# A change to a kernel

A Trainium2 kernel in Tile. Each change is traced through the code before it is run; then its result is given, and at the end why.

## The inputs

From the reference program:

~~~python
D_MODEL = 1024
BATCH = 1
SEQ = 256
DEPTH = 4
N_MIXERS = 4
HEAD_DIM = 64
RMS_EPS = 1e-6
NEG_INF = -1e30
TINY = 1e-30
Q_BLOCK = 128
A_HEADS = D_MODEL // HEAD_DIM
A_KV_HEADS = A_HEADS // 4
A_GROUP = A_HEADS // A_KV_HEADS
A_CMP_BLOCK = 32
A_CMP_STRIDE = 16
A_CMP_HIDDEN = 4 * HEAD_DIM
A_SEL_BLOCK = 64
A_SEL_TOPK = 16
A_WINDOW = 512
A_Q_BLOCK = 64
A_FORCE_BONUS = 1e3
A_SPLITS = (A_HEADS * HEAD_DIM,) + (A_KV_HEADS * HEAD_DIM,) * 6 + (3 * A_HEADS, D_MODEL)
A_IN = sum(A_SPLITS)
B_HEADS = D_MODEL // (2 * HEAD_DIM)
B_IN = 4 * D_MODEL
C_PATTERNS = ((128, 1), (512, 4), (2048, 16))
C_GROUPS = 3
C_HEADS = 4
C_V_DIM = D_MODEL // C_HEADS
C_Q_BLOCK = 64
C_IN = 2 * C_GROUPS * C_HEADS * HEAD_DIM + 2 * D_MODEL
D_HEADS = D_MODEL // HEAD_DIM
D_IN = 4 * D_MODEL
DEPTH_2 = 1
GRID_W = 64
NA_HEADS = 8
NA_HEAD_DIM = 64
NA_WIN_ROWS_MAX = 8
NA_WIN_COLS = 16
NA_WIDTH = NA_HEADS * NA_HEAD_DIM
MLA_HEADS = 8
MLA_Q_RANK = 256
MLA_KV_RANK = 128
MLA_NOPE_DIM = 64
def setup_inputs(seed=0):
    out = dict(first_inputs(seed))
    for name, value in second_inputs(seed + 1).items():
        if name != "x":
            out[name + "_2"] = value
    return out
def setup_inputs(seed=0):
    import zlib
    import numpy as np
    out = dict(_drawn_inputs(seed))
    spreads = {}
    factors = {'a_cmp_pos_k': 3.764,
     'b_lambda': 3.749,
     'b_sub_gain': 3.378,
     'b_ada_2': 4.562,
     'g_norm1_2': 8.0,
     'w_in_2': 3.036,
     'g_na_q_2': 8.0,
     'g_na_k_2': 8.0,
     'na_rpb_2': 8.0,
     'g_q_lat_2': 8.0,
     'w_uq_2': 8.0,
     'g_kv_lat_2': 8.0,
     'w_ukv_2': 4.933,
     'g_mla_q_2': 8.0,
     'g_mla_k_2': 8.0,
     'w_proj_na_2': 4.07,
     'w_proj_mla_2': 4.943,
     'w_out_2': 3.256,
     'g_norm2_2': 32.714,
     'e_bias_2': 12.843}
    for name, (base, spread) in spreads.items():
        noise = np.random.default_rng([zlib.crc32(name.encode()), seed]).standard_normal(out[name].shape)
        drawn = base * np.exp(spread * noise) if base else spread * noise
        out[name] = jnp.asarray(drawn.astype(out[name].dtype))
    for name, factor in factors.items():
        out[name] = (out[name] * factor).astype(out[name].dtype)
    return out
~~~

## The kernel

This version passes the check below. Parts that the changes do not touch are left out, as marked.

~~~python
import math
from contextlib import ExitStack
import numpy as np
import concourse.bass as bass
import concourse.tile as tile
from concourse import mybir
from concourse._compat import with_exitstack
F32 = mybir.dt.float32
F32R = mybir.dt.float32r
I32 = mybir.dt.int32
BF16 = mybir.dt.bfloat16
AF = mybir.ActivationFunctionType
OP = mybir.AluOpType
# ... lines 14 to 16 left out
S = 256
D = 1024
KT = D // P
EPS = 1e-6
BIG = 1e30
TINY = 1e-30
E = 64
LAM_INIT = 0.8 - 0.6 * math.exp(-0.3)
EXP_SET = "natural_log_exp_and_others"
def cols_chunk(w, cols, k0=0, nk=8):
    c = w[k0 * P:(k0 + nk) * P][:, cols]
    return c.reshape(nk, P, c.shape[1]).transpose(1, 0, 2).reshape(P, -1)
def rng(a, n):
    return np.arange(a, a + n)
ADA = {"bv": 0.5, "bk": 0.5, "bz": 0.5, "cv": 0.5, "ck": 0.5, "cz": 0.5, "cq": 0.4, "dv": 0.4, "dk": 0.4, "dz": 0.4, "dq": 2.0}
def chunk_table():
    t = []
    def add(name, key, cols, k0=0, nk=8):
        t.append((name, key, np.asarray(cols), k0, nk))
    def w_out(key, n):
        for half in range(2):
            for k0 in range(0, n, 4):
                add("out", key, rng(512 * half, 512), k0, 4)
    w = "a_w_in"
    add("vs", w, rng(1792, 256))
    add("vw", w, rng(2304, 256))
    add("kc", w, rng(1024, 256))
    add("vc", w, rng(1280, 256))
    add("ks", w, rng(1536, 256))
    for h in range(2):
        add("w1k", "a_cmp_w1_k", rng(0, 256), 8 * h)
    add("kw", w, rng(2048, 256))
    for h in range(2):
        add("w1v", "a_cmp_w1_v", rng(0, 256), 8 * h)
    add("gl", w, rng(2560, 48))
    for i in range(4):
        add("q", w, rng(256 * i, 256))
        add("z", w, rng(2608 + 256 * i, 256))
    w_out("a_w_out", 8)
    for key, okey in (("b_w_in", "b_w_out"), ("c_w_in", "c_w_out"), ("d_w_in", "d_w_out")):
        if key[0] == "c":
            for i in range(4):
                add("v", key, rng(1536 + 256 * i, 256))
            for i in range(3):
                add("k", key, rng(768 + 256 * i, 256))
            tiles = [(g, hp) for hp in range(2) for g in range(3)]
            for nm, i in (("q", 0), ("q", 1), ("z", 0), ("z", 1), ("q", 2), ("z", 2), ("z", 3)):
                if nm == "q":
                    add(nm, key, np.concatenate([rng(256 * g + 128 * hp, 128) for g, hp in tiles[2 * i:2 * i + 2]]))
                else:
                    add(nm, key, rng(2560 + 256 * i, 256))
        else:
# ... lines 69 to 75 stand in the diff
    for base, nm in ((0, "nq"), (512, "nk"), (1024, "nv")):
        for i in range(2):
            add(nm, w, rng(base + 256 * i, 256))
    for i in range(4):
        add("gate", w, rng(1952 + 256 * i, 256))
    for k0 in (0, 4):
        add("lat", w, rng(1536, 416), k0, 4)
    for i in range(4):
        add("gate", w, rng(2976 + 256 * i, 256))
        if i % 2 == 0:
            for j in range(2):
                add(*(("uq", "w_uq_2", rng(384 * j, 384), 0, 2) if i == 0 else ("ukv", "w_ukv_2", rng(512 * j, 512), 0, 1)))
    for i in range(2):
        add("pna", "w_proj_na_2", rng(512 * i, 512), 0, 4)
    for i in range(2):
        add("pmla", "w_proj_mla_2", rng(512 * i, 512), 0, 4)
    w_out("w_out_2", 8)
    add("router", "w_router_2", rng(0, 64))
    add("sg", "w_sh_gate_2", rng(0, 256))
    add("su", "w_sh_up_2", rng(0, 256))
    add("sd", "w_sh_down_2", rng(0, D), 0, 2)
    ada = [("ada", "w_ada_2", rng(512 * (i // 2), 512), 4 * (i % 2), 4) for i in range(24)]
    r, due = [], 0.0
    for c in t:
        r.append(c)
        due += ADA.get(c[1][0] + c[0], 0)
        while due > 0.999 and ada:
            due -= 1
            r.append(ada.pop(0))
    assert not ada
    t = r
    return t
CHUNKS = chunk_table()
def wkey(key, inputs):
    a = inputs[key]
    return a.reshape(a.shape[-2], a.shape[-1])
def lay_out(inputs):
    x = {}
    g = {k: np.asarray(v) for k, v in inputs.items()}
    x["w_all"] = np.concatenate(
        [cols_chunk(wkey(key, g), cols, k0, nk).ravel() for _, key, cols, k0, nk in CHUNKS])
    eg = g["w_exp_gate_2"][0].reshape(E, 8, P, 256).transpose(0, 2, 1, 3)
    eu = g["w_exp_up_2"][0].reshape(E, 8, P, 256).transpose(0, 2, 1, 3)
    ed = g["w_exp_down_2"][0].reshape(E, 2, P, D).transpose(0, 2, 1, 3)
    x["w_exp"] = np.concatenate([eg.reshape(E, P, 2048), eu.reshape(E, P, 2048), ed.reshape(E, P, 2048)], axis=2)
    x["x"] = g["x"].reshape(2, P, D)
    x["pos"] = np.ascontiguousarray(g["positions_2"].reshape(2, P).T)
    def col(a):
        return a.reshape(-1, P).T
    x["cols"] = np.concatenate([
# ... lines 126 to 188 left out
class Kernel:
# ... lines 190 to 192 left out
    def __init__(self, ctx, tc, ins, out, stop=None):
        self.ctx, self.tc, self.nc = ctx, tc, tc.nc
        self.ins, self.out, self.stop = ins, out, stop
# ... lines 196 to 203 left out
    def take(self, pool, name, *widths):
        t = pool.tile([P, sum(widths)], F32, name=name)
        self.nc.scalar.dma_start(t, self.ins[name])
# ... lines 207 to 220 left out
    def split(self, hi, lo, src):
        self.cut = self.nc.scalar.activation(hi, src, AF.Copy)
        self.nc.vector.tensor_tensor(lo, src, hi.bitcast(F32), OP.subtract)
    def rstd(self, ss, n, scale, tag):
        t = self.sm.tile([P, 3, n], F32, tag="rs" + tag, name="rs" + tag)
        self.nc.vector.tensor_scalar(t[:, 0], ss, -0.5 * scale, -0.5 * EPS, op0=OP.mult, op1=OP.add)
# ... lines 227 to 238 left out
    def silu2(self, out, a):
        self.tanh = self.nc.scalar.activation(out, a, AF.Tanh, scale=0.5)
        self.nc.vector.scalar_tensor_tensor(out, out, 1.0, a, op0=OP.add, op1=OP.mult)
    def stream_init(self):
# ... lines 243 to 245 left out
        for _, key, cols, _, nk in CHUNKS:
# ... lines 247 to 251 left out
    def stream_dma(self):
# ... lines 253 to 255 left out
        name, key, cols, k0, nk = CHUNKS[i]
        n = nk * len(cols)
        t = self.wp.tile([P, self.CH], F32, tag="raw", name=f"raw{i}", bufs=self.NRAW)
        src = self.ins["w_all"][self.offs[i]:self.offs[i] + P * n].rearrange("(p n) -> p n", p=P)
# ... lines 260 to 263 left out
    def stream_split(self):
# ... lines 265 to 272 left out
        if name == "ada":
            with self.tc.issue_after(self.normed.ins):
# ... lines 275 to 296 left out
    def ada(self, c0, k0, w):
# ... lines 298 to 310 left out
        cs = slice(c0 // P, c0 // P + 4)
        nc.vector.tensor_tensor(self.mcol[:, cs], b[:, 0:4], self.bada_col[:, cs], OP.add)
        if c0 == 6 * D - 512:
# ... lines 314 to 318 left out
    def proj_t(self, name, x, evac, nct=2):
        hi, lo = self.get(name)
        nk = hi.shape[1]
        for c0 in range(0, hi.shape[2] // P, 2):
            a = self.acc()
            av = a.rearrange("p (i t) -> p i t", i=2)
            for i in range(2):
                c = slice((c0 + i) * P, (c0 + i + 1) * P)
                for k in range(nk):
                    for j, (w, u) in enumerate(((hi, 0), (hi, 1), (lo, 0))):
                        self.nc.tensor.matmul(av[:, i, :], w[:, k, c], x[u][:, k, :],
                                              start=(k == 0 and j == 0), stop=(k == nk - 1 and j == 2))
                    if k % 2:
                        yield 660
            evac(c0, av)
    def proj_n(self, names, x, evac):
        a, k0 = [], 0
        for nn, name in enumerate(names):
            hi, lo = self.get(name)
            nk, n = hi.shape[1], hi.shape[2]
            for tt in range(2):
                if nn == 0:
                    a.append(self.acc())
                for k in range(nk):
                    for j, (w, u) in enumerate(((hi, 0), (hi, 1), (lo, 0))):
                        self.nc.tensor.matmul(a[tt][:, :n], x[u][:, k0 + k, tt * P:(tt + 1) * P], w[:, k, :],
                                              start=(nn == 0 and k == 0 and j == 0),
                                              stop=(nn == len(names) - 1 and k == nk - 1 and j == 2))
                    yield 3 * (n / 2.4 + 3)
                if nn == len(names) - 1:
                    evac(tt, a[tt][:, :n])
            k0 += nk
# ... lines 351 to 365 left out
    def drain(self, *gens):
        for g in gens:
            for _ in g:
                pass
    def weave(self, fg, bg, ratio):
        f = b = 0.0
        alive = True
        for c in fg:
            f += c
            while alive and b < f * ratio:
                try:
                    b += next(bg)
                except StopIteration:
                    alive = False
        for _ in bg:
            pass
# ... lines 382 to 388 left out
    def chain(self, *gens):
        for g in gens:
            yield from g
    def pre_norm(self, layer):
        nc = self.nc
        g = self.rowp.tile([P, D], F32, tag="gain", name="gain", bufs=2)
        nc.gpsimd.dma_start(g, self.ins["rows"][layer:layer + 1, :].to_broadcast([P, D]))
# ... lines 396 to 413 left out
    def square(self, junk, x, ss, i):
        self.nc.scalar.activation(junk, x, AF.Square, scale=D ** -0.5, accum_out=ss[:, i:i + 1])
# ... lines 416 to 442 left out
    def post_norm(self, layer):
        nc = self.nc
        gp = self.rowp.tile([P, D], F32, tag="gain", name="gain", bufs=2)
        nc.gpsimd.dma_start(gp, self.ins["rows"][4 + layer:5 + layer, :].to_broadcast([P, D]))
# ... lines 447 to 464 left out
    def late_pools(self):
# ... lines 466 to 468 left out
        self.ap_ = self.ap_scope.enter_context(self.tc.tile_pool(name="ap", bufs=1, reuse_waits="tile"))
# ... lines 470 to 479 left out
    def exp_min(self, out, s, nb, ssum):
# ... lines 481 to 485 left out
        nc.scalar.activation(out, sb[:, :n], AF.Exp, bias=m, scale=-1.0, accum_out=ssum)
        return m
    def setup(self):
        nc, ins = self.nc, self.ins
        nc.scalar.preload_act_table_set("silu_and_others")
        self.h = self.keep.tile([P, 2, D], F32, name="h")
        nc.sync.dma_start(self.h[:, 0], ins["x"][0])
        self.ident, self.dist, c0, c1, self.rowok, self.na_mask, self.inv_freq = self.take(self.const, "consts", P, S, 16, 16, 1, 64, 16)
        self.cdist = [c0, c1]
        nn = ins["cols"].shape[1]
        col = self.const.tile([P, nn], F32, name="col")
        nc.scalar.dma_start(col, ins["cols"])
# ... lines 498 to 508 left out
        for i in range(self.NRAW):
            self.stream_dma()
            if i == 0:
                nc.sync.dma_start(self.h[:, 1], ins["x"][1])
    def setup_late(self):
# ... lines 514 to 518 left out
        self.silu2(self.sc, self.c_col)
# ... lines 520 to 522 left out
    def lambdas(self):
        nc, ins = self.nc, self.ins
        sub = self.sub = self.const.tile([P, P], F32, name="sub")
        nc.gpsimd.dma_start(sub, ins["small"][256:384].rearrange("(o n) -> o n", o=1).to_broadcast([P, P]))
        lm = self.const.tile([P, 4, 64], F32, name="lm")
        nc.gpsimd.dma_start(lm.rearrange("p a b -> p (a b)"), ins["small"][0:256].rearrange("(o n) -> o n", o=1).to_broadcast([P, 256]))
# ... lines 529 to 532 left out
        nc.scalar.activation(le, le, AF.Exp)
# ... lines 534 to 537 left out
    def layer_a(self):
# ... lines 539 to 549 left out
        nc.scalar.dma_start(w2[:, 0], self.ins["w2k"].rearrange("p (k c) -> p k c", k=2))
        nc.scalar.dma_start(w2[:, 1], self.ins["w2v"].rearrange("p (k c) -> p k c", k=2))
        hid = cp.tile([64, 2, 256], F32, name="hid")
        def compress(i, nm, pos):
            xt = cp.tile([P, 4, S], F32, tag="xt", name="xt")
            def evac(c0, a):
# ... lines 556 to 561 left out
            self.drain(self.proj_t(nm, self.x, evac))
# ... lines 563 to 572 left out
        def hidden(i, nm, both):
            a = self.acc()
            for half in range(2):
                hi, lo = self.get(nm)
# ... lines 577 to 586 left out
        def evac_k(br):
            def f(c0, a):
                for ct in range(2):
                    for b in range(2):
                        g = 2 * ct + b
                        src = a[b * 64:(b + 1) * 64, ct, :]
                        for o in range(2):
                            self.split(kcat[o * 64:(o + 1) * 64, 0, g, br, :], kcat[o * 64:(o + 1) * 64, 1, g, br, :], src)
            return f
        self.drain(self.proj_t("ks", self.x, evac_k(0)))
        hidden(0, "w1k", bk)
        self.drain(self.proj_t("kw", self.x, evac_k(1)))
        hidden(1, "w1v", bv)
        z = {}
        def evac_z(g):
            def f(c0, a):
                z[g] = self.ap_.tile([P, 2, S], F32, tag="z", name="z", bufs=2)
                self.silu2(z[g], a)
            return f
        q = {}
        def evac_q(g):
            def f(c0, a):
                for ct in range(2):
                    for b in range(2):
                        hh = 2 * ct + b
                        t = self.ap_.tile([P, S], F32R, tag=f"q{hh}", name=f"q{hh}", bufs=2)
                        src = a[b * 64:(b + 1) * 64, ct, :]
                        nc.scalar.activation(t[0:64], src, AF.Copy, scale=-0.125)
                        nc.vector.scalar_tensor_tensor(t[64:128], src, -0.125, t[0:64].bitcast(F32),
                                                       op0=OP.mult, op1=OP.subtract)
                        q[g, hh] = t
            return f
# ... lines 619 to 624 left out
        nc.scalar.activation(gl, a[:48, :S], AF.Tanh, scale=0.5)
        first = self.proj_t("q", self.x, evac_q(0))
        for _ in range(KT):
            next(first)
# ... lines 629 to 637 left out
        nc.scalar.activation(ge, ge, AF.Tanh, scale=math.sqrt(2 / math.pi))
# ... lines 639 to 662 left out
        def s1(u):
# ... lines 664 to 683 left out
            for hh in range(4):
                nc.vector.scalar_tensor_tensor(pc[:, hh, :], self.cdist[qt], sl[4 * g + hh], b[:, hh * 16:(hh + 1) * 16],
                                               op0=OP.mult, op1=OP.add)
            mc = self.sm.tile([P, 4], F32, tag="mc", name="mc")
            nc.vector.tensor_reduce(mc, pc, AX.X, OP.min)
            nc.vector.tensor_tensor(pc, pc, mc[:, :, None].to_broadcast([P, 4, 16]), OP.subtract)
            nc.scalar.activation(pc, pc, AF.Exp, scale=-1.0)
            nc.vector.tensor_reduce(sums[:, 0, :], pc, AX.X, OP.add)
            st[u] = (p, pc, sums)
        def s2(u):
            g, qt = u
            nk = P * (qt + 1)
            p, pc, sums = st[u]
            w = self.sm.tile([P, 3, 4], F32, tag="w", name="w")
            nc.vector.tensor_scalar(sums, sums, TINY, None, op0=OP.max)
            nc.vector.reciprocal(w, sums)
            gv = gate[:, qt, :].rearrange("p (r h) -> p r h", r=3)[:, :, 4 * g:4 * g + 4]
            nc.vector.tensor_mul(w, w, gv)
            for hh in range(4):
                for br in range(2):
                    nc.vector.tensor_scalar(p[:, hh, br, :nk], p[:, hh, br, :nk], w[:, 1 + br, hh:hh + 1], None, op0=OP.mult)
            nc.vector.tensor_tensor(pc, pc, w[:, 0, :, None].to_broadcast([P, 4, 16]), OP.mult)
            pt = self.ap_.tile([P, 2, 2, 4, P], F32, tag="pt", name="pt", bufs=1)
            pct = self.ap_.tile([16, 4, P], F32, tag="pct", name="pct", bufs=1)
            for br in range(2):
                for kt in range(qt + 1):
                    b = self.bank("t", 2)
                    for hh in range(4):
                        nc.tensor.transpose(b[:, hh * P:(hh + 1) * P], p[:, hh, br, kt * P:(kt + 1) * P], self.ident)
                    self.copy(pt[:, br, kt], b.rearrange("p (h q) -> p h q", h=4))
            b = self.bank("t", 2)
            for hh in range(4):
                nc.tensor.transpose(b[:16, hh * P:(hh + 1) * P], pc[:, hh, :], self.ident)
            self.copy(pct, b[:16].rearrange("p (h q) -> p h q", h=4))
            st[u] = (pt, pct)
        def s3(u):
            g, qt = u
            pt, pct = st.pop(u)
            o = self.bank("o", 1)
            nc.tensor.matmul(o[:64], vc[:, g, :], pct[:15], start=True, stop=False)
            for br in range(2):
                for kt in range(qt + 1):
                    nc.tensor.matmul(o[:64], vn[:, kt, br, g * 64:(g + 1) * 64], pt[:, br, kt], start=False,
                                     stop=(br == 1 and kt == qt))
            ov = o[:64].rearrange("p (h q) -> p h q", h=4)
            gf = self.ap_.tile([P, 2, P], F32, tag="gf", name="gf", bufs=1)
            qs = slice(qt * P, (qt + 1) * P)
            zv = z[g][:, :, qs]
            nc.scalar.activation(gf[64:128], ov[:, 1::2, :], AF.Copy, scale=0.5)
# ... lines 733 to 746 stand in the diff
    def layer_b(self):
        nc = self.nc
        sl = slopes(8)
        kT = self.lp.tile([P, 8, S], F32, name="kT")
        vn = self.lp.tile([P, 2, D], F32, name="vn")
        sub, nlam = self.sub, self.nlam
        def evac_k(i):
            return lambda c0, a: self.copy(kT[:, 2 * i:2 * i + 2, :], a)
        z = {}
        def evac_z(i):
            def f(tt, a):
                if tt == 0:
                    z[i] = self.ap_.tile([P, 2, S], F32, tag="z", name="z", bufs=2)
                v = z[i][:, tt]
                self.silu2(v, a)
                v = v.rearrange("p (h d) -> p h d", h=2)
                nc.gpsimd.tensor_tensor(v, v, sub[:, None, :].to_broadcast([P, 2, P]), OP.mult)
            return f
        self.proj_v(vn)
        self.drain(*[self.proj_t("k", self.x, evac_k(i)) for i in range(4)])
        q = {}
        def evac_q(i):
            def f(c0, a):
                t = self.ap_.tile([P, 2, S], F32, tag="q", name="q", bufs=2)
                nc.scalar.activation(t, a, AF.Copy, scale=-0.125)
                q[2 * i], q[2 * i + 1] = t[:, 0, :], t[:, 1, :]
            return f
        self.late_pools()
        gt = self.gt_tiles()
        gn = self.lp.tile([P, 2, D], F32, name="gn")
        st = {}
        def s1(h):
            nb = self.neg_bias(self.dist, sl[h])
            p = self.ap_.tile([P, 2, 384], F32, tag="p", name="p", bufs=2)
            sums = self.sm.tile([P, 2, 2], F32, tag="sumb", name="sumb", bufs=3)
            for m in range(2):
                r = slice(m * 64, (m + 1) * 64)
                b = self.bank("s", 3)
                nc.tensor.matmul(b[:, 0:P], q[h][r, 0:P], kT[r, h, 0:P], start=True, stop=True)
                nc.tensor.matmul(b[:, P:384], q[h][r, P:S], kT[r, h, :], start=True, stop=True)
                self.exp_min(p[:, m, 0:P], b[:, 0:P], nb[:, P:S], sums[:, m, 0:1])
                self.exp_min(p[:, m, P:384], b[:, P:384], nb, sums[:, m, 1:2])
            st[h] = (p, sums)
        def s2(h):
            p, sums = st[h]
            w = self.sm.tile([P, 2, 2], F32, tag="wb", name="wb", bufs=3)
            nc.vector.tensor_scalar(sums, sums, TINY, None, op0=OP.max)
            nc.vector.reciprocal(w, sums)
            nc.vector.tensor_scalar(w[:, 1, :], w[:, 1, :], nlam, None, op0=OP.mult)
            for c, i in ((slice(0, P), 0), (slice(P, 384), 1)):
                nc.vector.tensor_scalar(p[:, 0, c], p[:, 0, c], w[:, 0, i:i + 1], None, op0=OP.mult)
                nc.vector.scalar_tensor_tensor(p[:, 0, c], p[:, 1, c], w[:, 1, i:i + 1], p[:, 0, c], op0=OP.mult, op1=OP.add)
            b = self.bank("t", 2)
            for i in range(3):
                nc.tensor.transpose(b[:, i * P:(i + 1) * P], p[:, 0, i * P:(i + 1) * P], self.ident)
            pt = self.ap_.tile([P, 3, P], F32, tag="pt", name="pt", bufs=2)
            self.copy(pt, b[:, :384].rearrange("p (k q) -> p k q", q=P))
            st[h] = pt
        def s3(h):
            pt = st.pop(h)
            o = self.bank("o", 1)
            hs = slice(h * P, (h + 1) * P)
            nc.tensor.matmul(o[:, :P], pt[:, 0], vn[:, 0, hs], start=True, stop=True)
            nc.tensor.matmul(o[:, P:S], pt[:, 1], vn[:, 0, hs], start=True, stop=False)
            nc.tensor.matmul(o[:, P:S], pt[:, 2], vn[:, 1, hs], start=False, stop=True)
            ob = self.ap_.tile([P, 2, P], F32, tag="ob", name="ob", bufs=2)
            ss = self.sm.tile([P, 2], F32, tag="oss", name="oss", bufs=3)
            sq = self.ap_.tile([P, 2, P], F32, tag="osq", name="osq", bufs=2)
            nc.vector.tensor_copy(ob, o[:, :S].rearrange("p (t d) -> p t d", t=2))
            for qt in range(2):
                nc.scalar.activation(sq[:, qt], ob[:, qt], AF.Square, accum_out=ss[:, qt:qt + 1])
            r = self.rstd(ss, 2, 1.0 / P, "b")
            for qt in range(2):
                nc.vector.scalar_tensor_tensor(gn[:, qt, hs], ob[:, qt], r[:, qt:qt + 1], z[h // 2][:, qt, (h % 2) * P:(h % 2 + 1) * P], op0=OP.mult, op1=OP.mult)
        def s4(h):
            b = self.bank("t", 2)
# ... lines 823 to 836 stand in the diff
        sl = slopes(12)
        pat = self.take(self.lp, "consts_c", S, S, S)
        kT = self.lp.tile([P, 6, S], F32, name="kT")
        qT = self.lp.tile([P, 6, S], F32, name="qT")
        vn = self.lp.tile([P, 2, D], F32, name="vn")
        zs = self.lp.tile([P, 8, S], F32, name="zs")
        self.proj_v(vn)
        self.drain(*[self.proj_t("k", self.x, (lambda i: lambda c0, a: self.copy(kT[:, 2 * i:2 * i + 2, :], a))(i)) for i in range(3)])
        proj_z = lambda i: self.proj_t("z", self.x, lambda c0, a: self.silu2(zs[:, 2 * i:2 * i + 2, :], a))
        def evac_q(i):
            return lambda c0, a: nc.scalar.activation(qT[:, 2 * i:2 * i + 2, :], a, AF.Copy, scale=-0.125)
        self.late_pools()
        gt = self.gt_tiles()
        st = {}
        def s1(h):
            r = slice((h % 2) * 64, (h % 2) * 64 + 64)
            p = self.ap_.tile([P, 3, 384], F32, tag="p", name="p", bufs=3)
            ml = self.sm.tile([P, 2, 2, 3], F32, tag="ml", name="ml", bufs=3)
            for g in range(3):
                nb = self.neg_bias(pat[g], sl[4 * g + h])
                b = self.bank("s", 3)
                qi = 3 * (h // 2) + g
                kk = kT[r, 2 * g + h // 2, :]
                nc.tensor.matmul(b[:, 0:P], qT[r, qi, 0:P], kk[:, 0:P], start=True, stop=True)
                nc.tensor.matmul(b[:, P:384], qT[r, qi, P:S], kk, start=True, stop=True)
                for qt, c, n in ((0, slice(0, P), nb[:, P:S]), (1, slice(P, 384), nb)):
                    m = self.exp_min(p[:, g, c], b[:, c], n, ml[:, 1, qt, g:g + 1])
                    nc.gpsimd.tensor_copy(ml[:, 0, qt, g:g + 1], m)
            st[h] = (p, ml)
        def s2(h):
            p, ml = st[h]
            m, l = ml[:, 0], ml[:, 1]
            w = self.sm.tile([P, 2, 2, 3], F32, tag="cw", name="cw", bufs=3)
            s = self.sm.tile([P, 2, 2], F32, tag="cs", name="cs", bufs=3)
            nc.vector.tensor_reduce(s[:, 0, :], m, AX.X, OP.min)
            nc.vector.tensor_tensor(w[:, 0], m, s[:, 0, :, None].to_broadcast([P, 2, 3]), OP.subtract)
            nc.scalar.activation(w[:, 0], w[:, 0], AF.Exp, scale=-1.0)
            nc.vector.tensor_tensor(w[:, 1], w[:, 0], l, OP.mult)
            nc.vector.tensor_reduce(s[:, 1, :], w[:, 1], AX.X, OP.add)
            nc.vector.reciprocal(s[:, 1, :], s[:, 1, :])
            nc.vector.tensor_tensor(w[:, 1], w[:, 0], s[:, 1, :, None].to_broadcast([P, 2, 3]), OP.mult)
            for c, i in ((slice(0, P), 0), (slice(P, 384), 1)):
                nc.vector.tensor_scalar(p[:, 0, c], p[:, 0, c], w[:, 1, i, 0:1], None, op0=OP.mult)
                for g in (1, 2):
                    nc.vector.scalar_tensor_tensor(p[:, 0, c], p[:, g, c], w[:, 1, i, g:g + 1], p[:, 0, c], op0=OP.mult, op1=OP.add)
            b = self.bank("t", 2)
            for i in range(3):
                nc.tensor.transpose(b[:, i * P:(i + 1) * P], p[:, 0, i * P:(i + 1) * P], self.ident)
            pt = self.ap_.tile([P, 384], F32, tag="pt", name="pt", bufs=3)
            self.copy(pt, b[:, :384])
            st[h] = pt
        def s3(h):
            pt = st.pop(h)
            o = self.bank("o", 1)
            ov = o.rearrange("p (j q) -> p j q", j=2)
            for j in range(2):
                c = slice(h * 256 + j * P, h * 256 + (j + 1) * P)
                nc.tensor.matmul(ov[:, j, :], vn[:, 0, c], pt[:, 0:S], start=True, stop=False)
                nc.tensor.matmul(ov[:, j, P:], vn[:, 1, c], pt[:, S:], start=False, stop=True)
# ... lines 896 to 908 stand in the diff
        tri, neg1 = self.take(self.lp, "consts_d", P, P)
        kT = self.lp.tile([P, 8, S], F32, name="kT")
        vn = self.lp.tile([P, 2, D], F32, name="vn")
# ... lines 912 to 920 stand in the diff
                t = self.ap_.tile([P, 2, S], F32, tag="q", name="q", bufs=2)
                nc.scalar.activation(t, a, AF.Copy, scale=0.125)
                q[2 * i], q[2 * i + 1] = t[:, 0, :], t[:, 1, :]
            return f
        self.late_pools()
        gt = self.gt_tiles()
        st = {}
        def s1(h):
            r = slice((h % 2) * 64, (h % 2) * 64 + 64)
            b = self.bank("s", 3)
            nc.tensor.matmul(b[:, 0:S], kT[r, h // 2, 0:P], q[h // 2][r, :], start=True, stop=False, skip_group_check=True)
            nc.tensor.matmul(b[:, S:S + P], kT[r, h // 2, P:S], q[h // 2][r, P:], start=False, stop=False, skip_group_check=True)
# ... lines 933 to 942 stand in the diff
        def s2(h):
            b, sp = st[h]
            nc.tensor.matmul(b[:, 0:S], tri, sp[:, 0:S], start=False, stop=False, skip_group_check=True)
            nc.tensor.matmul(b[:, P:S], neg1, sp[:, S:], start=False, stop=False, skip_group_check=True)
            nc.tensor.matmul(b[:, S:S + P], tri, sp[:, S:], start=False, stop=True, skip_group_check=True)
            a = self.ap_.tile([P, 384], F32, tag="a", name="a", bufs=3)
            nc.scalar.activation(a, b[:, :384], AF.Exp)
            self.causal(a)
            st[h] = a
        def s3(h):
            a = st.pop(h)
            if h % 2 == 0:
                st["o"] = self.bank("o", 1)
            o = st["o"]
            r = slice((h % 2) * 64, (h % 2) * 64 + 64)
            c = slice(h * 64, (h + 1) * 64)
            nc.tensor.matmul(o[r, :S], vn[:, 0, c], a[:, :S], start=True, stop=False)
            nc.tensor.matmul(o[r, P:S], vn[:, 1, c], a[:, S:], start=False, stop=True)
# ... lines 961 to 975 stand in the diff
        self.nc.gpsimd.affine_select(v, v, [[0, 2], [1, P]], OP.is_gt, 0.0, base=0, channel_multiplier=-1)
    def rope_angles(self):
        nc = self.nc
        pos = self.const.tile([P, 2], I32, name="pos")
        nc.scalar.dma_start(pos, self.ins["pos"])
        pf = self.const.tile([P, 2], F32, name="pf")
        nc.vector.tensor_copy(pf, pos)
        ang = self.const.tile([P, 2, 16], F32, name="ang")
        for t in range(2):
            nc.vector.tensor_scalar(ang[:, t], self.inv_freq, pf[:, t:t + 1], None, op0=OP.mult)
        n = self.const.tile([P, 2, 16], F32, name="turns")
        magic = 1.5 * 2.0 ** 23
        parts = pi_parts()
        for unit in (4096.0, 1.0):
            nc.vector.tensor_scalar(n, ang, 1.0 / (2 * math.pi * unit), magic, op0=OP.mult, op1=OP.add)
            nc.vector.tensor_scalar(n, n, magic, None, op0=OP.subtract)
            for c in parts:
                nc.vector.scalar_tensor_tensor(ang, n, -c * unit, ang, op0=OP.mult, op1=OP.add)
        pi = 3.1415925
        nc.vector.tensor_scalar(ang, ang, pi, -pi, op0=OP.min, op1=OP.max)
        self.sin = self.const.tile([P, 2, 16], F32, name="sin")
        self.cos = self.const.tile([P, 2, 16], F32, name="cos")
        half = self.const.tile([P, 1], F32, name="half")
        nc.vector.memset(half, math.pi / 2)
        nc.scalar.activation(self.sin, ang, AF.Sin)
        nc.vector.scalar_tensor_tensor(n, ang, -1.0, ang, op0=OP.mult, op1=OP.max)
        nc.scalar.activation(self.cos, n, AF.Sin, scale=-1.0, bias=half)
    def mod_norm(self, gain, i):
        nc = self.nc
        shift = self.mcol[:, 24 * i:24 * i + 8]
        g = self.sm.tile([P, 8], F32, tag="mg", name="mg")
        nc.vector.scalar_tensor_tensor(g, self.mcol[:, 24 * i + 8:24 * i + 16], 1.0, gain, op0=OP.add, op1=OP.mult)
        def norm(tt):
            u = self.rowp.tile([P, D], F32, tag="scr", name="scr", bufs=3)
            if tt == 0:
                self.u_tiles()
            r = self.row_rstd(u, tt)
            for j in range(2):
                c = slice(512 * j, 512 * j + 512)
                nc.vector.tensor_scalar(u[:, c], self.h[:, tt, c], r, None, op0=OP.mult)
                b = self.bank("t", 2)
                f = self.op.tile([P, 4, P], F32, tag="mf", name="mf", bufs=2)
                for k in range(4):
                    kk = 4 * j + k
                    nc.tensor.transpose(b[:, k * P:(k + 1) * P], u[:, kk * P:(kk + 1) * P], self.ident)
                for k in range(4):
                    kk = 4 * j + k
                    nc.vector.tensor_scalar(f[:, k], b[:, k * P:(k + 1) * P], g[:, kk:kk + 1], shift[:, kk:kk + 1],
                                            op0=OP.mult, op1=OP.add)
                d = lambda t: t[:, 4 * j:4 * j + 4, tt * P:(tt + 1) * P]
# ... lines 1026 to 1048 left out
    def block_2(self):
# ... lines 1050 to 1055 left out
        self.ap_ = scope.enter_context(self.tc.tile_pool(name="nap", bufs=1, reuse_waits="tile"))
        nab = self.lp2.tile([P, 8, 6, 64], F32, name="nab")
        nc.gpsimd.dma_start(nab.rearrange("p h j c -> p (h j c)"), self.ins["na_bias"])
# ... lines 1059 to 1061 left out
        def evac_g(i):
            def f(c0, a):
                v = sg[:, 2 * i:2 * i + 2, :]
                nc.scalar.activation(v, a, AF.Tanh, scale=0.5)
                nc.gpsimd.tensor_scalar(v, v, 0.5, 0.5, op0=OP.mult, op1=OP.add)
            return f
        gates = [self.proj_t("gate", self.x, evac_g(i)) for i in range(8)]
# ... lines 1069 to 1073 left out
            def f(tt, a):
                self.copy(t[:, tt], a.rearrange("p (h d) -> p h d", h=4), "av"[tt])
                if tt == 0:
                    return
                self.head_norm(t, 4, 64, "n")
                b = self.bank("t", 2)
                for u in range(2):
                    for j in range(2):
                        nc.tensor.transpose(b[:, (2 * j + u) * P:(2 * j + u + 1) * P], t[:, u, 2 * j:2 * j + 2, :], self.ident)
                nc.vector.tensor_scalar(dst[:, 2 * i:2 * i + 2, :], b.rearrange("p (j q) -> p j q", j=2), gain, None, op0=OP.mult)
# ... lines 1084 to 1113 left out
            def f(h):
                pt = st.pop(h)
                if h % 2 == 0:
                    st["o"] = self.bank("o", 1)
                o = st["o"]
                r = slice((h % 2) * 64, (h % 2) * 64 + 64)
                for kt in range(2):
                    nc.tensor.matmul(o[r, :S], v(h, kt), pt[:, kt], start=(kt == 0), stop=(kt == 1))
                if h % 2:
                    self.split(dst[0][:, h // 2, :], dst[1][:, h // 2, :], o[:, :S])
# ... lines 1124 to 1126 left out
        self.weave(self.pipeline([n1, n2, n3], list(range(8)), cost), self.chain(*gates[:4]), 1.0)
# ... lines 1128 to 1134 left out
        self.ap_ = lat_scope.enter_context(self.tc.tile_pool(name="latp", bufs=1, reuse_waits="tile"))
# ... lines 1136 to 1140 left out
        def evac_lat(tt, a):
# ... lines 1142 to 1145 left out
            nc.scalar.activation(sq[:, :P], lat[:, tt, 256:384], AF.Square, scale=2 ** 0.5, accum_out=lss[:, tt, 1:2])
# ... lines 1147 to 1172 left out
            def f(tt, a):
                self.copy(t[:, tt], a.rearrange("p (h d) -> p h d", h=4), "av"[tt])
                if tt == 0:
                    return
                self.rope(t[:, :, :, 64:96], 4)
                self.head_norm(t, 4, 96, "m")
                to_heads(t, i, mq, qg[:96, 1:2])
# ... lines 1180 to 1182 left out
            def f(tt, a):
                av = a.rearrange("p (h d) -> p h d", h=4)
                nc.vector.tensor_copy(t[:, tt, :, 0:64], av[:, :, 0:64])
                nc.scalar.activation(vm[:, tt, 256 * i:256 * i + 256].rearrange("p (h d) -> p h d", h=4), av[:, :, 64:128], AF.Copy)
                if tt == 0:
                    return
                nc.gpsimd.tensor_copy(t[:, :, :, 64:96], krot[:, :, None, :].to_broadcast([P, 2, 4, 32]))
                self.head_norm(t, 4, 96, "m")
                to_heads(t, i, mk, self.gmk[:96])
            return f
        def m1(h):
# ... lines 1194 to 1200 left out
            for qt in range(2):
                self.last_exp = nc.scalar.activation(p[:, qt], b[:, qt * S:(qt + 1) * S], AF.Exp, bias=m[:, qt:qt + 1], accum_out=l[:, qt:qt + 1])
            st[h] = (p, l)
        m3 = pv(lambda h, kt: vm[:, kt, h * 64:(h + 1) * 64], ym)
        def latents():
            yield from self.proj_n(["lat", "lat"], self.x, evac_lat)
            yield from gates[4]
            for i in range(2):
                yield from self.proj_n(["uq"], qlT, evac_uq(i))
            yield from gates[5]
            yield from gates[6]
            for i in range(2):
                yield from self.proj_n(["ukv"], klT, evac_ukv(i))
            yield from gates[7]
        self.drain(latents())
        lat_scope.close()
        mlap = ExitStack()
        self.ap_ = mlap.enter_context(self.tc.tile_pool(name="mlap", bufs=1, reuse_waits="tile"))
        self.u_tiles()
        gt = self.x
        def evac_pna(i):
            def f(c0, a):
                c = 4 * i + c0
                nc.vector.tensor_tensor(sg[:, c:c + 2, :], a, sg[:, c:c + 2, :], OP.mult)
            return f
        def evac_pmla(i):
            def f(c0, a):
                c = 4 * i + c0
                t = self.ap_.tile([P, 2, S], F32, tag="mt", name="mt", bufs=2)
                nc.vector.tensor_tensor(t, a, sg[:, 8 + c:10 + c, :], OP.mult)
                nc.vector.tensor_tensor(t, t, sg[:, c:c + 2, :], OP.add)
                self.split(gt[0][:, c:c + 2, :], gt[1][:, c:c + 2, :], t)
            return f
        self.weave(self.pipeline([m1, n2, m3], list(range(8)), cost),
                   self.chain(*[self.proj_t("pna", yn, evac_pna(i)) for i in range(2)]), 0.5)
        self.drain(*[self.proj_t("pmla", ym, evac_pmla(i)) for i in range(2)])
        mlap.close()
        with self.tc.issue_after(self.last_exp.ins):
            nc.scalar.preload_act_table_set("silu_and_others")
# ... lines 1240 to 1352 left out
    def norm_2(self):
# ... lines 1354 to 1357 left out
        nc.gpsimd.dma_start(gr, self.ins["rows"][8:9, :].to_broadcast([P, D]))
# ... lines 1359 to 1373 left out
    def moe(self):
# ... lines 1375 to 1381 left out
        before, self.erow, self.ecol, self.crow, self.ccol, self.crow9, self.slot, self.enum = \
# ... lines 1383 to 1392 left out
        nc.gpsimd.dma_start(eb, self.ins["small"][384:448].rearrange("(o n) -> o n", o=1).to_broadcast([P, E]))
# ... lines 1394 to 1397 left out
        def evac_router(tt, a):
            nc.scalar.activation(sc[:, tt], a, AF.Tanh, scale=0.5)
            nc.vector.tensor_scalar(sc[:, tt], sc[:, tt], 0.5, 0.5, op0=OP.mult, op1=OP.add)
            nc.vector.tensor_tensor(sel[:, tt], sc[:, tt], eb, OP.add)
        def evac_gate(tt, a):
            self.silu2(sa[:, tt], a)
# ... lines 1404 to 1434 left out
    def units(self, num, hn, y):
# ... lines 1436 to 1459 left out
        def load(big, u, j, h):
            e = nc.sync.value_load(self.eid[0:1, col(big, u):col(big, u) + 1], min_val=0, max_val=E - 1)
            src = half([None, None, self.ins["w_exp"][bass.ds(e, 1), :, 4096:6144].rearrange("o p n -> p (o n)")], j, h) if j == 2 else \
                self.ins["w_exp"][bass.ds(e, 1), :, 2048 * j + 1024 * h:2048 * j + 1024 * h + 1024].rearrange("o p n -> p (o n)")
# ... lines 1464 to 1536 left out
        def down(big, u, hf):
# ... lines 1538 to 1549 left out
            nc.scalar.activation(yo[0][:, c], a, AF.Copy, scale=g)
# ... lines 1551 to 1615 left out
        def chain(big, u=0):
            with tc.If((n_big if big else n_small) > u) as c:
                unit(big, u)
                if u + 1 < size(big):
                    chain(big, u + 1)
                else:
                    last(big, u)
            if u:
                with c.Else():
                    last(big, u - 1)
# ... lines 1626 to 1647 left out
        chain(True)
        nc.scalar.preload_act_table_set("silu_and_others")
        chain(False)
    def finish(self):
        self.nc.sync.dma_start(self.out.rearrange("b (t p) d -> p (b t) d", p=P), self.h)
    def run(self):
# ... lines 1654 to 1657 left out
        for i, f in enumerate(layers):
# ... lines 1659 to 1668 left out
            with ExitStack() as s:
                self.lp = s.enter_context(tc.tile_pool(name="lp", bufs=1, reuse_waits="tile"))
                self.scope = s
                if i == 0:
# ... lines 1673 to 1675 left out
                    with tc.issue_after(self.normed.ins), tc.issue_after(self.cut.ins):
# ... lines 1677 to 1682 left out
def tile_kernel(ctx, tc, ins, out, stop=None):
    Kernel(ctx, tc, ins, out, stop).run()
def kernel(**inputs):
# ... lines 1686 to 1689 left out
    ins = {k: nc.dram_tensor(f"in_{k}_dram", a.shape, mybir.dt.from_np(a.dtype), kind="ExternalInput").ap()
           for k, a in arrays.items()}
    out = nc.dram_tensor("out_0_dram", (1, S, D), F32, kind="ExternalOutput").ap()
    with tile.TileContext(nc) as tc:
        tile_kernel(tc, ins, out)
    r = _run(nc, [{f"in_{k}_dram": a for k, a in arrays.items()}], core_ids=[0])
    return r.results[0]["out_0_dram"]
~~~

## The check

Each version is built for the chip and then run in the instruction-level simulator with its race detector on. The run must end, and the outputs must be finite and agree with the reference within bounds. A version can fail by a data race, a semaphore race, a deadlock, NaN or inf, wrong values, a read of memory that it has not written, or a refusal by the build. The simulator fills memory that was never written with NaN and refuses most reads of bytes that still belong to an earlier tile. Tile gives a tile its slot at its first write; tiles of one tag take their slots in the order in which the code first writes them, while other ready work may be reordered; a deadlock over slots is found when the kernel is built.

## Change 1, to the kernel above

~~~diff
--- before.py
+++ after.py
@@ -69,7 +69,7 @@
             for base, nm in ((2048, "v"), (1024, "k")):
                 for i in range(4):
                     add(nm, key, rng(base + 256 * i, 256))
-            for nm, i in [(nm, i) for i in range(4) for nm in "qz"] if key[0] == "b" else [(nm, i) for nm in "zq" for i in range(4)]:
+            for nm, i in [(nm, i) for i in range(4) for nm in "qz"]:
                 add(nm, key, rng((0 if nm == "q" else 3072) + 256 * i, 256))
         w_out(okey, 8)
     w = "w_in_2"
@@ -733,14 +733,11 @@
             nc.vector.scalar_tensor_tensor(gf[0:64], ov[:, 0::2, :], 0.5, zv[0:64], op0=OP.mult, op1=OP.mult)
             nc.vector.tensor_tensor(gf[64:128], gf[64:128], zv[64:128], OP.mult)
             self.split(gt[0][:, 2 * g:2 * g + 2, qs], gt[1][:, 2 * g:2 * g + 2, qs], gf)
-        qz = lambda g: self.chain(self.proj_t("q", self.x, evac_q(g)), self.proj_t("z", self.x, evac_z(g)))
-        self.drain(first, self.proj_t("z", self.x, evac_z(0)))
+        self.drain(first)
         for g in range(4):
             fg = self.pipeline([s1, s2, s3], [(g, 0), (g, 1)], [2700, 1800, 3500])
-            if g < 3:
-                self.weave(fg, qz(g + 1), 1.0)
-            else:
-                self.drain(fg)
+            bg = [self.proj_t("z", self.x, evac_z(g))] + ([self.proj_t("q", self.x, evac_q(g + 1))] if g < 3 else [])
+            self.weave(fg, self.chain(*bg), 1.0)
         with self.tc.issue_after(self.cut.ins), self.tc.issue_after(self.normed.ins):
             self.lambdas()
         self.finish_layer(gt, self.post_norm(0))
@@ -823,14 +820,11 @@
             for t in range(2):
                 nc.tensor.transpose(b[:, t * P:(t + 1) * P], gn[:, t, h * P:(h + 1) * P], self.ident)
             self.split(gt[0][:, h, :], gt[1][:, h, :], b[:, :S])
-        qz = lambda i: self.chain(self.proj_t("q", self.x, evac_q(i)), self.proj_n(["z"], self.x, evac_z(i)))
-        self.drain(qz(0))
+        self.drain(self.proj_t("q", self.x, evac_q(0)))
         for i in range(4):
             fg = self.pipeline([s1, s2, s3, s4], [2 * i, 2 * i + 1], [1300, 330, 660, 220])
-            if i < 3:
-                self.weave(fg, qz(i + 1), 1.0)
-            else:
-                self.drain(fg)
+            bg = [self.proj_n(["z"], self.x, evac_z(i))] + ([self.proj_t("q", self.x, evac_q(i + 1))] if i < 3 else [])
+            self.weave(fg, self.chain(*bg), 2.3)
         self.finish_layer(gt, self.post_norm(1))
     def layer_c(self):
         nc = self.nc
@@ -896,13 +890,10 @@
             gf = self.ap_.tile([P, 2, S], F32, tag="gf", name="gf", bufs=2)
             nc.vector.scalar_tensor_tensor(gf, ov, 0.5, zs[:, 2 * h:2 * h + 2, :], op0=OP.mult, op1=OP.mult)
             self.split(gt[0][:, 2 * h:2 * h + 2, :], gt[1][:, 2 * h:2 * h + 2, :], gf)
-        self.drain(self.proj_t("q", self.x, evac_q(0)), self.proj_t("q", self.x, evac_q(1)), proj_z(0), proj_z(1))
+        self.drain(self.proj_t("q", self.x, evac_q(0)), self.proj_t("q", self.x, evac_q(1)), proj_z(0))
         for i in range(2):
             fg = self.pipeline([s1, s2, s3], [2 * i, 2 * i + 1], [2000, 330, 1300])
-            if i < 1:
-                self.weave(fg, self.chain(self.proj_t("q", self.x, evac_q(2)), proj_z(2), proj_z(3)), 1.0)
-            else:
-                self.drain(fg)
+            self.weave(fg, self.chain(*[proj_z(1), self.proj_t("q", self.x, evac_q(2))] if i == 0 else [proj_z(2), proj_z(3)]), 1.5)
         self.finish_layer(gt, self.post_norm(2))
     def layer_d(self):
         nc = self.nc
@@ -912,9 +903,16 @@
         zs = self.lp.tile([P, 8, S], F32, name="zs")
         self.proj_v(vn)
         self.drain(*[self.proj_t("k", self.x, (lambda i: lambda c0, a: self.copy(kT[:, 2 * i:2 * i + 2, :], a))(i)) for i in range(4)])
-        self.drain(*[self.proj_t("z", self.x, (lambda i: lambda c0, a: self.silu2(zs[:, 2 * i:2 * i + 2, :], a))(i)) for i in range(4)])
-        with self.tc.issue_after(self.tanh.ins):
-            table = nc.scalar.preload_act_table_set(EXP_SET)
+        with self.tc.issue_after(self.cut.ins):
+            nc.scalar.preload_act_table_set(EXP_SET)
+        def evac_z(i):
+            def f(c0, a):
+                v = zs[:, 2 * i:2 * i + 2, :]
+                nc.scalar.activation(v, a, AF.Exp, scale=-1.0)
+                nc.scalar.activation(v, v, AF.Ln, bias=1.0)
+                nc.scalar.activation(v, v, AF.Exp, scale=-1.0)
+                nc.vector.tensor_tensor(v, v, a, OP.mult)
+            return f
         q = {}
         def evac_q(i):
             def f(c0, a):
@@ -933,10 +931,9 @@
             x = b[:, :384]
             e = self.ap_.tile([P, 384], F32, tag="e", name="e", bufs=2)
             sp = self.ap_.tile([P, 384], F32, tag="sp", name="sp", bufs=3)
-            with self.tc.issue_after(table.ins):
-                nc.scalar.activation(e, x, AF.Abs)
-                nc.scalar.activation(e, e, AF.Exp, scale=-1.0)
-                nc.scalar.activation(e, e, AF.Ln, bias=1.0)
+            nc.scalar.activation(e, x, AF.Abs)
+            nc.scalar.activation(e, e, AF.Exp, scale=-1.0)
+            nc.scalar.activation(e, e, AF.Ln, bias=1.0)
             nc.vector.scalar_tensor_tensor(sp, x, 0.0, e, op0=OP.max, op1=OP.add)
             self.causal(sp)
             st[h] = (b, sp)
@@ -961,15 +958,13 @@
             if h % 2:
                 j = h // 2
                 gf = self.ap_.tile([P, S], F32, tag="gf", name="gf", bufs=2)
-                nc.vector.scalar_tensor_tensor(gf, o[:, :S], 0.5, zs[:, j, :], op0=OP.mult, op1=OP.mult)
+                nc.vector.tensor_tensor(gf, o[:, :S], zs[:, j, :], OP.mult)
                 self.split(gt[0][:, j, :], gt[1][:, j, :], gf)
         self.drain(self.proj_t("q", self.x, evac_q(0)))
         for i in range(4):
             fg = self.pipeline([s1, s2, s3], list(range(4 * i, 4 * i + 4)), [650, 860, 650])
-            if i < 3:
-                self.weave(fg, self.proj_t("q", self.x, evac_q(i + 1)), 0.7)
-            else:
-                self.drain(fg)
+            bg = [self.proj_t("z", self.x, evac_z(i))] + ([self.proj_t("q", self.x, evac_q(i + 1))] if i < 3 else [])
+            self.weave(fg, self.chain(*bg), 1.4)
         self.finish_layer(gt, self.post_norm(3))
     def causal(self, t):
         v = t.rearrange("p (b q) -> p b q", b=3)[:, 0::2, :]
~~~

### Trace

1. The hunks in order.
   - Chunk table: layer D's z and q columns now alternate q, z like layer B's.
   - Layer A: `z` for group g moves into the weave of group g (tag "z", bufs 2; accumulators from `acc()`), followed by q of g+1.
   - Layer B: the same, using `proj_n`, ratio 2.3.
   - Layer C: only `proj_z(0)` is drained first. z1 and q2 are woven with heads 0 and 1, then z2 and z3 with heads 2 and 3, ratio 1.5; tile `zs`.
   - Layer D: silu is rebuilt from Exp, Ln, Exp and a product into `zs`. The table preload is moved, the `issue_after(table.ins)` is dropped, and the 0.5 is dropped from `gf`. z is woven at ratio 1.4.

2. Does the stream order match consumption?
   - Layer A's table is q0 z0 q1 z1 and so on. `first` takes q0, then the bg chains take z0 q1, z1 q2, z2 q3, z3.
   - Layer B is q0, then z0 q1, and so on.
   - Layer C's table is `("q", 0), ("q", 1), ("z", 0), ("z", 1), ("q", 2), ("z", 2), ("z", 3)`. Consumption is q0 q1 z0, z1 q2, z2 z3.
   - Layer D is now q0 z0 q1 z1 and so on, and is consumed in that order.
   - `proj_t` calls `self.get(name)` only when the generator is first advanced, and `chain` is lazy. All four orders agree.

3. Does `assert not ada` survive the new layer D order? Layer B adds 12 × 0.5 = 6, and layer C adds 4 + 1.5 + 1.2 = 6.7. Layer D adds 1.6 + 1.6 + 1.6 + 8 = 12.8. The total is 25.5 against 24 entries, and the 24th is popped at D's q3, where the sum reaches 25.1. The assertion holds.

4. Cost of one z projection. A z chunk has 256 columns and nk = 8. In `proj_t`, `for c0 in range(0, hi.shape[2] // P, 2)` makes one trip, i makes two, and `if k % 2: yield 660` fires at k = 1, 3, 5, 7. That is 8 yields, 5280 in all. `evac(c0, av)` follows the eighth yield, so it is traced only on the ninth `next`. The weave calls `next(bg)` while `b < f * ratio`, so the evacuation needs f × ratio above 5280.

5. Stage order. The body of `pipeline` is left out (within lines 382 to 388). The s1/s2/s3 structure with `st` passing results is that of a skewed pipeline: s1 of the next unit stands beside s2 of the present one. The steps below take a stage as traced and its cost then yielded, as `proj_t` does with its matmuls. The opposite placement is weighed at the end.

6. Layer A: is `z[g]` assigned before `s3((g, 0))` evaluates `z[g][:, :, qs]`? Before that s3, f is at least 2700 + 2700 + 1800 = 7200. At ratio 1.0 this exceeds 5280, so the ninth `next` has run evac. For g = 3 the ninth `next` runs evac and then ends the chain. Tag "z" with bufs 2 sees z0, z1, z2, z3 in order, each read only in its own group's s3. This closes.

7. Layer B: `proj_n` yields 3 × (256/2.4 + 3) = 329, eight times for each tt, 5264 in all. The tt = 1 evac comes on the 17th `next`. `s3(2i)` reads both `z[i][:, qt]`. Before it, f is at least 1300 + 1300 + 330 = 2930, and 2930 × 2.3 = 6739, above 5264. Both halves are traced first. At ratio 1.0 this would have failed, so the 2.3 is needed. `q[2i+2]` and its neighbour are finished before the weave returns.

8. Layer C, trip i = 0: heads 0 and 1.
   - `qi = 3 * (h // 2) + g` gives 0 to 2, which q0 and q1 (columns 0 to 3) hold.
   - `s3(0)` reads `zs[:, 0:2]`, drained beforehand.
   - `s3(1)` reads `zs[:, 2:4]`, written by `proj_z(1)`. Costs before it are 2000, then 2000 + 330, then 330 + 1300, which sum to 5960. 5960 × 1.5 = 8940, above 5280. This closes.
   - q2 fills columns 4 and 5 before trip 1, because the weave drains bg.

9. Layer C, trip i = 1: heads 2 and 3, bg = z2 then z3, 10560 in all.
   - `s3(2)` reads `zs[:, 4:6]`. f before it is at least 4330, and 4330 × 1.5 = 6495, above 5280, so z2 is there.
   - `s3(3)` reads `zs[:, 2 * h:2 * h + 2]`, that is columns 6 and 7, whose only writer is the evac of `proj_z(3)`. Is it traced first? Every stage except `s3(3)` itself gives f = 5960, and 5960 × 1.5 = 8940.
   - Thirteen yields give b = 8580, still below 8940. The fourteenth gives 9240 and the loop stops. Z2 used eight of them, so z3 stands at its sixth yield, with i = 1 of its matmuls still incomplete and evac untraced.
   - `s3(3)` therefore issues `scalar_tensor_tensor(gf, ov, 0.5, zs[:, 6:8, :], ...)` with no earlier write to those columns. Tile derives dependencies from program order, so the later silu2 becomes a write after this read and cannot feed it.
   - `zs` received its slot at z0's write, so the bytes of columns 6 and 7 are whatever stood there before.

10. Could stage order alter that? Ascending or deepest-first order inside a tick leaves the same 5960, since `s3(3)` is alone in the last tick. Only a cost yielded before its stage would add 1300: 7260 × 1.5 = 10890, above 10560, and the evac would come first. The unprinted body alone decides this.

11. Layer D timing: `gf` is built only for odd h, first at h = 4i + 1. f before its s3 is 650 + 1510 + 2160 = 4320, and 4320 × 1.4 = 6048, above 5280. Heads 4i to 4i + 3 need `zs` columns 2i and 2i + 1, which is exactly z(i). This closes.

12. Layer D arithmetic: Exp(−a), Ln(1 + ·), Exp(−·) gives sigmoid(a). Times a, that is silu, so dropping the 0.5 is right. Overflow would need a below about −88, which nothing printed suggests. The product has one PSUM operand, `a`, and one in SBUF, legal for VectorE. The three ACTIVATEs and the product are ordered through `v`. The Trainium skill on activation tables says exp and ln share `natural_log_exp_and_others`, and that the back end puts a load before an activation that needs one, so dropping the table edge costs no correctness.

13. Accumulators: each woven projection takes one `acc()` and evacuates it before taking the next, and `proj_n` does so for each tt. No extra bank is held at once.

14. Weighing: layers A, B and D trace z in time. Layer C's last head reads `zs[:, 6:8]` before `proj_z(3)` writes it, on every schedule, if a stage is traced before its cost is yielded. The remaining doubt is the unprinted `pipeline` body. The forecast is a read of bytes that this tile never wrote.

Verdict before the run: it reads memory that it has not written, or goes out of bounds (chance of passing: 33 in 100).

### Result

The version read memory that it had not written, or went out of bounds.

~~~text
RuntimeError: Attempt to read data for sbuf tensor zs_4413 (id: 632) accessed memory that's potentially conflicting with
  - g0_3098 (line 475, id: 425)
~~~

## Trying a fix

Step 9 found this fault: the message's `zs_4413` is layer C's `zs`, whose last columns `s3(3)` reads before `proj_z(3)` writes them; `g0_3098` (line 475) is the conflicting tile. The weave must trace both projections first, so its ratio must exceed 10560 / 5960.

~~~diff
--- before.py
+++ after.py
@@ -894,5 +894,5 @@
         for i in range(2):
             fg = self.pipeline([s1, s2, s3], [2 * i, 2 * i + 1], [2000, 330, 1300])
-            self.weave(fg, self.chain(*[proj_z(1), self.proj_t("q", self.x, evac_q(2))] if i == 0 else [proj_z(2), proj_z(3)]), 1.5)
+            self.weave(fg, self.chain(*[proj_z(1), self.proj_t("q", self.x, evac_q(2))] if i == 0 else [proj_z(2), proj_z(3)]), 2.0)
         self.finish_layer(gt, self.post_norm(2))
     def layer_d(self):
~~~

At ratio 2.0 the weave allows 5960 × 2.0 = 11920 before `s3(3)`, above 10560, so the seventeenth `next` traces the last evacuation. Trip 0 still consumes z1 and q2 in stream order, and no tile or bank is added. The remaining risk is a later fault in layer D, whose new silu and table order run only after layer C; its printed timing, 6048 against 5280, holds. Chance of passing: 84 in 100.

The patched version passed the check.

The pass confirms the cause and that the message's `zs_4413` is layer C's, since only that ratio changed; the patched version was not run on a chip. The patch cures the fault. It keeps the overlap, but trip 0 needed no higher ratio, and order still hangs on cost constants. At ratio 1.5, moving `proj_z(2)` to the end of trip 0's chain would also serve by the same count: it leaves 5280 against 8940.

## Why change 1 failed

The rule comes from the code: until the foreground ends, `weave` advances the background only `while alive and b < f * ratio`, and Tile takes dependencies from the order in which instructions are traced. Before the change, z2 and z3 were woven in the first trip, whose closing `for _ in bg` finished both before head 2. A chip would be harmed: head 3 would be gated with stale bytes (not run).

The trace in hindsight. The forecast was right, and by the real cause; step 9 decided it.

Steps 5 and 10 rested on the left-out body of `pipeline`. The result settles that doubt: with a cost yielded before its stage, the evacuation would have come first. The pass of the patched version also bears out steps 6, 7 and 11, since layers A, B and D are unchanged there, as well as the chunk order of step 2 and the silu of step 12. For step 7 it shows that 2.3 is enough, not that it is needed: by that step's own sums any ratio above 5264 / 2930, about 1.8, is enough.

To carry over. When a producer moves into a background generator paced by cost, sum the foreground cost before each first reader in the same weave, multiply by the ratio, and require it to exceed all yields of every chained generator up to and including that producer, since the evacuation runs one `next` after the last yield. Check the last unit of each trip, where two chained projections may both have to be done, as in layer C's second trip.
